# A change to a kernel

A Trainium2 kernel in raw Bass. Each change is traced through the code before it is run; then its result is given, and at the end why.

## The inputs

From the reference program:

~~~python
D_MODEL = 1024
BATCH = 1
SEQ = 1024
DEPTH = 1
GRID_W = 64
N_MEM = 256
HEAD_DIM = 64
NA_HEADS = 8
NA_WIDTH = NA_HEADS * HEAD_DIM
NA_KH = 8
NA_KW = 16
RW_HEADS = 4
RW_WIDTH = RW_HEADS * HEAD_DIM
RW_LORA_W = 64
RW_LORA_A = 64
RW_LORA_G = 128
RW_PROJ = 3 * RW_WIDTH + 2 * RW_LORA_W + 2 * RW_LORA_A + RW_LORA_G
MEM_HEADS = 4
MEM_WIDTH = MEM_HEADS * HEAD_DIM
D_MIX = NA_WIDTH + RW_WIDTH + MEM_WIDTH
P_IN = 3 * NA_WIDTH + RW_PROJ + MEM_WIDTH
MOE_GROUPS = 4
MOE_EXPERTS_PER_GROUP = 4
MOE_EXPERTS = MOE_GROUPS * MOE_EXPERTS_PER_GROUP
MOE_TOP_K = 2
MOE_D_FF = 512
MOE_BLOCK = 128
RMS_EPS = 1e-6
RW_GN_EPS = 64e-5
kernel_name = 'hybrid_natten_rwkv7_hmoe_encoder'
~~~

The reference program's inputs, by name, type and shape:

~~~text
x: float32 [1, 1024, 1024]
mem: float32 [1, 256, 1024]
attn_norm_w: float32 [1, 1024]
w_in: float32 [1, 1024, 2944]
na_q_norm_w: float32 [1, 64]
na_k_norm_w: float32 [1, 64]
na_rpb: float32 [1, 8, 15, 31]
rw_mu_prev: float32 [1, 1152]
rw_mu_next: float32 [1, 1152]
rw_w0: float32 [1, 2, 256]
rw_w2: float32 [1, 2, 64, 256]
rw_a0: float32 [1, 2, 256]
rw_a2: float32 [1, 2, 64, 256]
rw_g2: float32 [1, 128, 256]
rw_k_k: float32 [1, 256]
rw_k_a: float32 [1, 256]
rw_r_k: float32 [1, 4, 64]
rw_ln_w: float32 [1, 256]
rw_ln_b: float32 [1, 256]
mem_norm_w: float32 [1, 1024]
w_mem_kv: float32 [1, 1024, 512]
mem_q_norm_w: float32 [1, 64]
mem_k_norm_w: float32 [1, 64]
w_out: float32 [1, 1024, 1024]
ffn_norm_w: float32 [1, 1024]
moe_w_group: float32 [1, 1024, 4]
moe_b_group: float32 [1, 4]
moe_w_expert: float32 [1, 1024, 16]
moe_b_expert: float32 [1, 16]
moe_w_gate: float32 [1, 16, 1024, 512]
moe_w_up: float32 [1, 16, 1024, 512]
moe_w_down: float32 [1, 16, 512, 1024]
~~~

## The kernel

This version passes the check below. Parts that the changes do not touch are left out, as marked.

~~~python
from contextlib import ExitStack
import math
import concourse.bass as bass
from concourse import mybir
F32 = mybir.dt.float32
I32 = mybir.dt.int32
ALU = mybir.AluOpType
ACT = mybir.ActivationFunctionType
AX = mybir.AxisListType
ds = bass.ds
P = 128
D = 1024
KD = D // P
SEQ = 1024
TT = SEQ // P
NMEM = 256
HD = 64
# ... lines 18 to 21 left out
RW_PAIRS = 2
# ... lines 23 to 25 left out
CHUNK = 64
NCH = SEQ // CHUNK
# ... lines 28 to 66 left out
CCOLS = dict(ident=128, pair_ones=128, ones=128, before=128, fold=64, eps=1, gn_eps=1,
# ... lines 68 to 98 left out
S_R, S_K, S_V, S_LW, S_LA, S_LG = (C_RW + n for n in (0, 2, 4, 6, 7, 8))
S_BONUS = (S_R, S_R + 1)
UNITS = [(d, p) for d in range(2) for p in range(RW_PAIRS)]
HALVES = [(h, half) for h in range(2) for half in range(2)]
SIDE = 32
def step_chunk(i, d):
    return i if d == 0 else NCH - 1 - i
# ... lines 106 to 121 left out
    width, at, skip, run = (KEY_WIDTH[v], 0, KW // 2 - 1, KW) if v == MID else (PITCH, 1, SIDE_Q if v == LEFT else 0, KW + SIDE_Q - 1)
# ... lines 123 to 148 left out
def projection(nc, s):
    with ExitStack() as c:
        def sb(name, shape):
            return c.enter_context(nc.sbuf_tensor("pj_" + name, shape, F32))
        def sem(name):
            return c.enter_context(nc.semaphore("pj_" + name))
        F_B, F_A, F_R, F_K = range(4)
        w = sb("w", [P, 2, KD, P])
        unit = [sb(f"unit{d}", [P, NCH, 4, CHUNK]) for d in range(2)]
        qw = sb("qw", [P, 2])
        spare = sb("spare", [P, 1])
        one = sb("one", [P, 1])
        one_in = sem("one_in")
        keep = sb("keep", [P, RWC])
        ps = c.enter_context(nc.psum_tensor("pj_ps", [P, 2, 2, 512], F32))
# ... lines 164 to 192 left out
        vt = s.proj[:, S_K:S_K + 2, :].rearrange("p n (c v) -> p n c v", v=HD)
# ... lines 194 to 215 left out
        def chunks(ap):
            return ap.rearrange("p (c t) -> p c t", t=CHUNK)
# ... lines 218 to 253 left out
        def _(sp):
# ... lines 255 to 261 left out
            def store_inverses(p):
                sp.wait_ge(finished, p + 1)
                for d, src in enumerate((ti[p], am[p])):
# ... lines 265 to 276 left out
            for t, col in enumerate(ORDER[:PLAIN_TILES]):
# ... lines 278 to 314 left out
        def _(pe):
# ... lines 316 to 328 left out
            def lora_pair(w, rhs, p):
# ... lines 330 to 332 left out
                for half in range(2):
                    for d, dst in enumerate((ps_g[:, half, :], ps_n[:, half * 512:(half + 1) * 512])):
# ... lines 335 to 340 left out
            def couplings(d, p):
# ... lines 342 to 345 left out
                left, right = (F_A, F_B) if d == 0 else (F_B, F_A)
                for ch in range(NCH):
                    q0, q1 = ch % 2 * CHUNK, (ch % 2 + 1) * CHUNK
                    for h in range(2):
                        p0, p1 = h * HD, (h + 1) * HD
                        mm = pe.matmul(ps_g[q0:q1, h, ch // 2 * CHUNK:(ch // 2 + 1) * CHUNK], unit[d][p0:p1, ch, left, :], unit[d][p0:p1, ch, right, :],
                                       start=True, stop=True)
                mm.then_inc(round_done, 1)
            def turn_values(p, part):
                begin()
                for k in range(8):
                    tok = slice((part * 8 + k) * CHUNK, (part * 8 + k + 1) * CHUNK)
                    for h in range(2):
                        p0, p1 = h * HD, (h + 1) * HD
                        mm = pe.matmul(ps_g[p0:p1, h, k * HD:(k + 1) * HD], s.proj[p0:p1, S_V + p, tok], s.ident[p0:p1, p0:p1], start=True, stop=True)
# ... lines 361 to 370 left out
            def memory_keys(j):
                for k in range(KD):
                    mm = pe.matmul(ps[:, 1, 0, j * NMEM:(j + 1) * NMEM], kv_w[:, k, j * P:(j + 1) * P], memT[:, k, :], start=(k == 0), stop=(k == KD - 1))
                mm.then_inc(kv_done, 1)
            def memory_values(m):
                for k in range(KD):
                    mm = pe.matmul(ps[:, 1, 1, m * 256:(m + 1) * 256], memT[:, k, m * P:(m + 1) * P], kv_w[:, k, 256:512], start=(k == 0), stop=(k == KD - 1))
# ... lines 378 to 400 left out
            for t, half in [(0, 0), (1, 0), (0, 1), (1, 1), *((t, half) for t in range(2, C_ALL) for half in range(2))]:
# ... lines 402 to 416 left out
                for n in range(KD):
                    if (t, half, n) in between:
                        turn_rows(MEM_TILES + between[t, half, n])
                    if t < PLAIN_TILES:
                        mm = pe.matmul(ps[:, t % 2, half, :], w_tile(t)[:, n, :], s.hT[:, n, half * 512:(half + 1) * 512],
                                       start=(n == 0), stop=(n == KD - 1))
                    else:
                        b = 2 * (t - PLAIN_TILES) + half
                        mm = pe.matmul(ps[:, t % 2, half, :], s.hT[:, n, b * P:(b + 1) * P], w_v[:, n, :], start=(n == 0), stop=(n == KD - 1))
# ... lines 426 to 460 left out
        def _(act):
# ... lines 462 to 471 left out
            def exponents(d, p):
# ... lines 473 to 475 left out
                act.activation(unit[d][:, :, F_A, :], unit[d][:, :, F_A, :], ACT.Exp, scale=-DECAY)
                act.activation(unit[d][:, :, F_R, :], chunks(incl), ACT.Exp, scale=-DECAY)
                act.activation(s.ec[:, n, :], chunks(cum[d])[:, :, CHUNK - 1], ACT.Exp, scale=-DECAY).then_inc(exped_part, 1)
                act.wait_ge(exped_part, 2 * p + d + 1)
                act.activation(cum[d], incl, ACT.Exp, scale=DECAY).then_inc(exped, 1)
# ... lines 481 to 486 left out
            def gate(p):
                act.wait_ge(round_done, 13 + p)
                act.activation(s.mixT[:, 4 + p, :].rearrange("p (a n) -> p a n", a=2), ps_g[:, :, :], ACT.Copy).then_inc(taken, 1)
            def values(p, part):
                act.wait_ge(round_done, (19 if p else 15) + part)
                for h in range(2):
                    p0, p1 = h * HD, (h + 1) * HD
                    o = act.activation(vt[p0:p1, p, part * 8:(part + 1) * 8, :].rearrange("p c v -> p (c v)"), ps_g[p0:p1, h, :], ACT.Copy)
# ... lines 495 to 497 left out
            for n in range(NORM_TILES):
# ... lines 499 to 503 left out
                act.activation(spare[:, :], s.eps, ACT.Copy)
                act.activation(row_sq, raw[n], ACT.Square, accum_out=row_st[:, n, 0:1]).then_inc(row_sum, 1)
                act.wait_ge(row_sum, n + 1)
                act.activation(row_st[:, n, 1:2], row_st[:, n, 0:1], ACT.Sqrt, bias=s.eps, scale=1.0 / D).then_inc(row_std, 1)
            act.wait_ge(kv_done, 4)
            for m in range(2):
                act.activation(s.mv[:, m, :], ps[:, 1, 1, m * 256:(m + 1) * 256], ACT.Copy).then_inc(values_out, 1)
            for t, col in enumerate(ORDER):
                if item(t) is not None:
# ... lines 513 to 519 left out
                    act.activation(spare[:, :], s.eps, ACT.Copy)
# ... lines 521 to 531 left out
                if item(t) is not None:
# ... lines 533 to 537 left out
                    last = act.activation(std[:, 0:512], ps_n[:, 0:512], ACT.Sqrt, bias=s.eps, scale=1.0 / HD)
                    if ln > 512:
                        for h in range(2):
                            o, p0 = (1 - h) * HD, h * HD
                            last = act.activation(std[p0:p0 + HD, 512:], ps_n[o:o + HD, 512:], ACT.Sqrt, bias=s.eps[p0:p0 + HD, :], scale=1.0 / HD)
# ... lines 543 to 558 left out
                both = ps[:, t % 2, :, :].rearrange("p a b -> p (a b)")
                if t < RW_TILES:
                    act.wait_ge(prepared, 1)
                    act.activation(s.proj[:, col, :], both, ACT.Copy, scale=keep[:, col - C_RW:col - C_RW + 1]).then_inc(out0, 1)
                else:
# ... lines 564 to 568 left out
                    if col < C_K:
                        for R in range(2):
                            o = act.activation(s.proj[:, col, R * 512:(R + 1) * 512].rearrange("p (t r c) -> p r t c", r=SIDE_Q, c=SIDE_Q),
                                               ps[:, t % 2, R, :].rearrange("p (r t c) -> p r t c", r=SIDE_Q, c=SIDE_Q), ACT.Copy)
                        o.then_inc(plain_out, 1)
                    else:
                        act.activation(v_rows[t - PLAIN_TILES] if t >= PLAIN_TILES else s.proj[:, col, :], both, ACT.Copy).then_inc(plain_out, 1)
# ... lines 576 to 597 left out
        def _(dve):
# ... lines 599 to 604 left out
            def shifted(t):
                n = ORDER[t] - C_RW
                src, dst = ps[:, t % 2, :, :].rearrange("p a b -> p (a b)"), s.proj[:, ORDER[t], :]
# ... lines 608 to 626 left out
            def cumulate(d, p):
# ... lines 628 to 634 left out
                else:
                    total = chunks(cum[d])[:, :, CHUNK - 1:CHUNK].to_broadcast([P, NCH, CHUNK])
# ... lines 637 to 655 left out
            def mask(d, p):
# ... lines 657 to 659 left out
                for q in range(4):
                    p0, p1 = q * SIDE, (q + 1) * SIDE
                    out = dt[p0:p1, d * 16:(d + 1) * 16, :].rearrange("p (h k) j -> p h k j", h=2)
                    src = ps_g[p0:p1, :, :].rearrange("p h (k c) -> p h k c", c=CHUNK)[:, :, :, q % 2 * SIDE:(q % 2 + 1) * SIDE]
                    below = s.below[p0:p1, :].unsqueeze(1).unsqueeze(1).to_broadcast([SIDE, 2, 8, SIDE])
# ... lines 665 to 694 left out
            for n in range(1, NORM_TILES):
                norm_rows(n)
                store_rows(n - 1)
                if n == MEM_TILES + 3:
                    dve.wait_ge(kv_done, 2)
                    for j in range(2):
                        dve.tensor_copy(s.mkT[:, j, :], ps[:, 1, 0, j * NMEM:(j + 1) * NMEM]).then_inc(keys_out, 1)
            store_rows(NORM_TILES - 1)
            dve.tensor_copy(s.key_rows[:, :], s.keys)
            for n, name in enumerate(("naq_w", "mq_w")):
# ... lines 705 to 768 left out
HALF_P = P // 2
BASE = [0, 2 * HALF_P]
def attention(nc, s):
    with ExitStack() as c:
        def sb(name, shape):
            return c.enter_context(nc.sbuf_tensor(f"at_{name}", shape, F32))
        def sem(name):
            return c.enter_context(nc.semaphore(f"at_{name}"))
# ... lines 777 to 779 left out
        nothing = sb("nothing", [P, NMEM])
# ... lines 781 to 812 left out
        def values(i):
            return [n for n, (t, R, a) in enumerate(V_TILES) if t == COLUMN_ORDER[i]]
# ... lines 815 to 836 left out
        def _(pool):
# ... lines 838 to 842 left out
            for i, t in enumerate(COLUMN_ORDER):
                for m, n in enumerate(values(i)):
# ... lines 845 to 856 left out
        def _(pe):
            def scores(k):
# ... lines 859 to 861 left out
                for R in range(2):
# ... lines 863 to 865 left out
                    for h in range(2):
                        p0, p1 = h * HALF_P, (h + 1) * HALF_P
                        o0 = slot(R, h) * HALF_P
                        q = s.proj[p0:p1, (C_MQ if mem else C_Q) + j, (R * NQ + t) * HALF_P:(R * NQ + t + 1) * HALF_P]
                        if mem:
                            mm = pe.matmul(ps_s[o0:o0 + HALF_P, k % 2, R, 0:n], q, s.mkT[p0:p1, j, :], start=True, stop=True)
                        else:
                            grid = s.proj[p0:p1, C_K + j, :].rearrange("p (r c) -> p r c", c=GRID_W)
# ... lines 874 to 876 left out
            def turn(k):
                pe.wait_ge(scaled, k + 1)
                pe.wait_ge(pt_ready, k) if k else pe.wait_ge(zeroed, 2)
                for R in range(2):
                    for a in range(pieces(k, R)):
                        o0 = a % 2 * HALF_P
                        for b in range(2):
                            p0, p1 = b * HALF_P, (b + 1) * HALF_P
                            mm = pe.matmul(ps_t[o0:o0 + HALF_P, b, BASE[R] + a // 2 * HALF_P:BASE[R] + (a // 2 + 1) * HALF_P],
                                           pr(k, R)[p0:p1, k % 3, a * HALF_P:(a + 1) * HALF_P], diag[p0:p1, k % 2, R, :], start=True, stop=True)
# ... lines 887 to 917 left out
        def _(dve):
# ... lines 919 to 936 left out
            def scale(k):
# ... lines 938 to 942 left out
                dve.tensor_tensor(diag[:, k % 2, :, :], s.fold.unsqueeze(1).to_broadcast([P, 2, HALF_P]),
                                  inv[:, k % 2, :].unsqueeze(2).to_broadcast([P, 2, HALF_P]), ALU.mult).then_inc(scaled, 1)
            def store(k):
                mem, j, t = STEPS[k]
                dve.wait_ge(summed, k + 1)
                if mem:
                    out = s.mixT[:, 6 + j, :].rearrange("p (R t q) -> p R t q", R=2, t=NQ)[:, :, t, :]
                    dve.tensor_copy(out, ps_o[:, k % 2, 0:P].rearrange("p (R q) -> p R q", R=2)).then_inc(stored, 1)
                else:
                    grid = s.mixT[:, j, :].rearrange("p (R r t c) -> p R r t c", R=2, r=SIDE_Q, t=NQ)[:, :, :, t, :]
                    dve.tensor_copy(grid, ps_o[:, k % 2, 0:P].rearrange("p (R r c) -> p R r c", R=2, r=SIDE_Q)).then_inc(stored, 1)
            for x in range(N + 4):
                if x < N:
                    bias(x)
                if 1 <= x <= N:
                    scale(x - 1)
                if x >= 4:
                    store(x - 4)
        @block.scalar
        def _(act):
            for x in range(N + 2):
                if x < N:
                    for R in range(2):
                        act.wait_ge(biased, 2 * x + R + 1)
                        if x >= 3 and R == 0:
                            act.wait_ge(turned, x - 2)
                        if x == len(MEMORY_STEPS):
                            act.wait_ge(near_zeroed, R + 1)
                        n = keys_of(x, R)
                        act.activation(pr(x, R)[:, x % 3, 0:n], ssb[R][:, x % 2, 0:n], ACT.Exp, bias=nm[:, x % 2, R:R + 1], scale=-1.0,
                                       accum_out=rs[:, x % 3, R:R + 1]).then_inc(exped, 1)
                if x >= 2:
                    k = x - 2
                    act.wait_ge(turned, k + 1)
                    if k >= 2:
                        act.wait_ge(summed, k - 1)
                    cols = BASE[1] + -(-pieces(k, 1) // 2) * HALF_P
                    act.activation(ptb[:, k % 2, :, 0:cols], ps_t[:, :, 0:cols], ACT.Copy).then_inc(pt_ready, 1)
def factors(s, i, d, h, first):
    row = 4 * CHUNK
    return bass.AP(s.p_dram.tensor, ((2 * d * NCH + step_chunk(i, d)) * P + h * HD) * row + first * CHUNK,
                   [[row, HD if first else P], [NCH * P * row, 2], [1, 3 * CHUNK]])
def load_products(sp, s, i):
    for d in range(2):
        straight = s.units[i % 3][:, 2 * d:2 * d + 2, 0:3, :].rearrange("p n f t -> p n (f t)")
        sp.dma_start(straight, factors(s, i, d, 0, 0)).then_inc(s.unit_in[i % 3], 16)
def load_exchanged(pool, s, i):
    for d in range(2):
        for h in range(2):
            exchanged = s.exchanged[i % 3][(1 - h) * HD:(2 - h) * HD, 2 * d:2 * d + 2, 1:4, :].rearrange("p n f t -> p n (f t)")
            pool.dma_start(exchanged, factors(s, i, d, h, 1)).then_inc(s.exchanged_in[i % 3], 16)
def load_inverses(sp, s, i):
    for q, (h, half) in enumerate(HALVES):
        for d in range(2):
            matrix = ((d * 2 + h) * NCH + step_chunk(i, d)) * 2 + half
            src = bass.AP(s.t_dram.tensor, matrix * SIDE * SIDE, [[SIDE, SIDE], [P * SIDE * SIDE, 2], [1, SIDE]])
            sp.dma_start(s.ring[q * SIDE:(q + 1) * SIDE, i % 4, 2 * d:2 * d + 2, half * SIDE:(half + 1) * SIDE], src).then_inc(s.ring_in[i % 4], 16)
def fill_identity(pool, s, i):
    for block in (s.units[i][:, :, 3, :], s.exchanged[i][:, :, 0, :]):
        pool.tensor_copy(block, s.fold.unsqueeze(1).to_broadcast([P, len(UNITS), CHUNK])).then_inc(s.identity_in, 1)
HEADS = [(0, HD), (HD, P)]
ALTERNATE = [2 * (m % 2) + m // 2 for m in range(len(UNITS))]
def solved(d, second):
    half = d if not second else 1 - d
    return half * SIDE, [(h * HD + half * SIDE, h * HD + (half + 1) * SIDE) for h in range(2)]
def scan(nc, s):
    NU = len(UNITS)
    with ExitStack() as c:
        def sb(name, shape):
            return c.enter_context(nc.sbuf_tensor("sc_" + name, shape, F32))
        def sem(name):
            return c.enter_context(nc.semaphore("sc_" + name))
        vt = s.proj[:, S_K:S_K + 2, :].rearrange("p n (c v) -> p n c v", v=HD)
        yb = s.proj[:, 0:2, :].rearrange("p n t -> p (n t)").rearrange("p (c n v) -> p c n v", n=RW_PAIRS, v=HD)
        room = s.wd[0].rearrange("p k n -> p (k n)")
        lm = room[:, 0:12 * NU * HD].rearrange("p (b n f v) -> p b n f v", b=2, n=NU, f=6)
        room = s.wd[1].rearrange("p k n -> p (k n)")
        wu, st, stp, sq = (room[:, a * HD:b * HD] for a, b in ((0, 4 * NU), (4 * NU, 5 * NU), (5 * NU, 6 * NU), (6 * NU, 6 * NU + 4 * RW_PAIRS)))
        wu = wu.rearrange("p (n f v) -> p n f v", n=NU, f=4)
        st, stp = (t.rearrange("p (n v) -> p n v", n=NU) for t in (st, stp))
        sq = s.sq = sq.rearrange("p (b a n v) -> p b a n v", b=2, a=2, n=RW_PAIRS)
        moment = s.moment
        ps = c.enter_context(nc.psum_tensor("sc_ps", [P, 2 * NU, 512], F32))
# ... lines 1026 to 1033 stand in the diff
            return yb[:, NCH - 1 - i:i + 1:2 * i + 1 - NCH, :, :]
        def made(n):
            bank = NU + 2 * (n % 2)
            return ps[:, bank:bank + 2, n // 2 * MADE:(n // 2 + 1) * MADE]
        nc.all_engine_barrier()
        block = c.enter_context(nc.Block())
        @block.sync
        def _(sp):
            def load_piece(n):
                if n < 2 * len(ATTENTION):
                    k, half = ATTENTION[n // 2], slice(n % 2 * 512, n % 2 * 512 + 512)
                    sp.dma_start(s.w_out[:, k, half], s.inp["w_out"][k * P:(k + 1) * P, half]).then_inc(s.w_out_in, 16)
            for i in range(2, NCH):
                if i >= 3:
                    sp.wait_ge(y_sum, NU * (i - 2))
                load_products(sp, s, i)
                if i >= 4:
                    sp.wait_ge(u_sum, NU * (i - 3))
                load_inverses(sp, s, i)
                load_piece(i - 2)
        @block.gpsimd
        def _(pool):
            fill_identity(pool, s, 2)
            for i in range(2, NCH):
                if i >= 3:
                    pool.wait_ge(prods, NU * (i - 2))
                load_exchanged(pool, s, i)
        @block.tensor
        def _(pe):
            def products(i, turn):
                n = ALTERNATE[turn]
                if turn == 0:
                    pe.wait_ge(s.unit_in[i % 3], 32 * (i // 3 + 1))
                    pe.wait_ge(s.exchanged_in[i % 3], 64 * (i // 3 + 1))
                    if i < 3:
                        pe.wait_ge(s.identity_in, 2 * (i + 1))
                if i or turn >= 2:
                    pe.wait_ge(masked, i * NU + turn - 1)
                straight, exchanged = s.units[i % 3], s.exchanged[i % 3]
                for p0, p1 in HEADS:
                    pe.matmul(made(turn)[p0:p1, 0, :].rearrange("p (f t) -> p f t", f=3), straight[p0:p1, n, 0, :], straight[p0:p1, n, 1:4, :], start=True, stop=True)
                for h, (p0, p1) in enumerate(HEADS):
# ... lines 1076 to 1081 stand in the diff
            for i in range(NCH):
                f, t_inv, b = s.units[i % 3], s.ring[:, i % 4], i % 2
                for turn, n in enumerate(ALTERNATE):
                    (d, p), at = UNITS[n], i * NU + turn
                    ch = step_chunk(i, d)
                    pe.wait_ge(masked, at + 1)
                    pe.wait_ge(s_out, at + 1)
                    if i:
                        pe.wait_ge(y_out, at - NU + 1)
                    for p0, p1 in HEADS:
                        pe.matmul(ps[p0:p1, n, W:W + HD], f[p0:p1, n, 1, :], st[p0:p1, n, :], start=True, stop=False)
                    for p0, p1 in HEADS:
                        mm = pe.matmul(ps[p0:p1, n, W:W + HD], lm[p0:p1, b, n, 4, :], vt[p0:p1, p, ch, :], start=False, stop=True)
                    mm.then_inc(w_sum, 1)
                if i + 1 < NCH:
                    products(i + 1, 0)
                pe.wait_ge(s.ring_in[i % 4], 128 * (i // 4 + 1))
                for turn, n in enumerate(ALTERNATE):
                    at = i * NU + turn
                    pe.wait_ge(w_out, at + 1)
                    c0, rows = solved(UNITS[n][0], False)
                    for p0, p1 in rows:
                        mm = pe.matmul(ps[p0:p1, n, SOLVED:SOLVED + HD], t_inv[p0:p1, n, c0:c0 + SIDE], wu[p0:p1, n, 0, :], start=True, stop=True)
                    mm.then_inc(first_sum, 1)
                if i + 1 < NCH:
                    products(i + 1, 1)
                for turn, n in enumerate(ALTERNATE):
                    at = i * NU + turn
                    pe.wait_ge(first_out, at + 1)
                    c0, outs = solved(UNITS[n][0], True)
                    for (p0, p1), (o0, o1) in zip(solved(UNITS[n][0], False)[1], outs):
                        mm = pe.matmul(ps[o0:o1, n, LOW:LOW + HD], lm[p0:p1, b, n, 0, c0:c0 + SIDE], wu[p0:p1, n, 1, :], start=True, stop=True)
                    mm.then_inc(low_sum, 1)
                if i + 1 < NCH:
                    products(i + 1, 2)
                for turn, n in enumerate(ALTERNATE):
                    at = i * NU + turn
                    pe.wait_ge(low_out, at + 1)
                    c0, rows = solved(UNITS[n][0], True)
                    for p0, p1 in rows:
                        mm = pe.matmul(ps[p0:p1, n, SOLVED:SOLVED + HD], t_inv[p0:p1, n, c0:c0 + SIDE], wu[p0:p1, n, 2, :], start=True, stop=True)
# ... lines 1123 to 1139 stand in the diff
                n, at = ALTERNATE[turn], i * NU + turn
                dve.wait_ge(prods, at + 1)
                if i >= 2:
                    dve.wait_ge(y_sum, at - 2 * NU + 1)
                dve.tensor_tensor(lm[:, i % 2, n, :, :].rearrange("p (m f) c -> p m (f c)", m=2), made(turn),
                                  s.l_mask[UNITS[n][0]].rearrange("p (m x) -> p m x", m=2), ALU.mult).then_inc(masked, 1)
            def centre(i):
                at = i - FINAL + 1
                dve.wait_ge(y_out, NU * (i + 1))
                if at > 3:
                    dve.wait_ge(y_centred, 2 * (at - 3))
                dve.tensor_reduce(moment[:, i % 3, MEAN], final_y(i), AX.X, ALU.add).then_inc(y_summed, 1)
                dve.wait_ge(y_summed, at)
                for side, ch in enumerate((NCH - 1 - i, i)):
                    dve.scalar_tensor_tensor(out=yb[:, ch], in0=moment[:, i % 3, MEAN, side].unsqueeze(2).to_broadcast([P, RW_PAIRS, HD]), scalar=-1.0 / HD,
                                             in1=yb[:, ch], op0=ALU.mult, op1=ALU.add).then_inc(y_centred, 1)
            def spread(i):
                at = i - FINAL + 1
                dve.wait_ge(y_squared, at)
                if at > 3:
                    dve.wait_ge(y_rooted, at - 3)
                dve.tensor_reduce(moment[:, i % 3, VAR], sq[:, i % 2], AX.X, ALU.add).then_inc(y_spread, 1)
            def scale(i):
                at = i - FINAL + 1
                dve.wait_ge(y_rooted, at)
                if at > 3:
                    dve.wait_ge(y_scaled, at - 3)
                dve.reciprocal(moment[:, i % 3, RATE], moment[:, i % 3, ROOT]).then_inc(y_inverted, 1)
                dve.wait_ge(y_inverted, at)
                dve.wait_ge(y_centred, 2 * at)
                dve.tensor_tensor(final_y(i), final_y(i), moment[:, i % 3, RATE].unsqueeze(3).to_broadcast([P, 2, RW_PAIRS, HD]), ALU.mult).then_inc(y_scaled, 1)
            def statistics(i):
                if i - 3 >= FINAL:
                    scale(i - 3)
                if FINAL <= i - 2 < NCH:
                    spread(i - 2)
                if FINAL <= i - 1 < NCH:
                    centre(i - 1)
            dve.memset(ps[:, 0:NU, SOLVED:LOW + HD], 0.0).then_inc(cleared, 1)
            dve.memset(st[:, :, :], 0.0).then_inc(s_out, NU)
            for n in range(NU):
                mask(0, n)
            for i in range(NCH):
                statistics(i)
                if i + 1 < NCH:
                    mask(i + 1, 0)
                    mask(i + 1, 1)
                for turn, n in enumerate(ALTERNATE):
                    at = i * NU + turn
                    dve.wait_ge(low_sum, at + 1)
                    dve.tensor_tensor(wu[:, n, 2, :], ps[:, n, LOW:LOW + HD], wu[:, n, 0, :], ALU.add).then_inc(low_out, 1)
                if i + 1 < NCH:
                    mask(i + 1, 2)
                    mask(i + 1, 3)
                for turn, n in enumerate(ALTERNATE):
                    (d, p), at = UNITS[n], i * NU + turn
                    ch = step_chunk(i, d)
                    dve.wait_ge(y_sum, at + 1)
                    dve.wait_ge(pre_scaled, at + 1)
                    dve.scalar_tensor_tensor(out=st[:, n, :], in0=ps[:, n, STATE:STATE + HD], scalar=s.ec[:, n, ch:ch + 1], in1=stp[:, n, :],
                                             op0=ALU.mult, op1=ALU.add).then_inc(s_out, 1)
                    if i < NCH // 2:
                        dve.tensor_copy(yb[:, ch, p, :], ps[:, n, Y:Y + HD]).then_inc(y_out, 1)
                    else:
                        dve.tensor_tensor(yb[:, ch, p, :], ps[:, n, Y:Y + HD], yb[:, ch, p, :], ALU.add).then_inc(y_out, 1)
        @block.scalar
        def _(act):
            def square(i):
                at = i - FINAL + 1
                act.wait_ge(y_centred, 2 * at)
                if at > 2:
                    act.wait_ge(y_spread, at - 2)
                act.activation(sq[:, i % 2], final_y(i), ACT.Square).then_inc(y_squared, 1)
            def root(i):
                at = i - FINAL + 1
                act.wait_ge(y_spread, at)
                if at > 3:
                    act.wait_ge(y_inverted, at - 3)
                act.activation(moment[:, i % 3, ROOT], moment[:, i % 3, VAR], ACT.Sqrt, bias=s.gn_eps, scale=1.0 / HD).then_inc(y_rooted, 1)
            def statistics(i):
                if FINAL <= i - 2 < NCH:
                    root(i - 2)
                if FINAL <= i - 1 < NCH:
# ... lines 1223 to 1236 stand in the diff
                statistics(i)
MEAN, VAR, ROOT, RATE = range(4)
FINAL = NCH // 2
ATTENTION, RWKV = (0, 1, 2, 3, 6, 7), (4, 5)
EARLY = 2
def out_products(pe, s, t, half, chunks):
    for k in chunks:
        mm = pe.matmul(s.ps_out[:, t % 2, half * 512:(half + 1) * 512], s.mixT[:, k, t * P:(t + 1) * P],
                       s.w_out[:, k, half * 512:(half + 1) * 512], start=(k == ATTENTION[0]), stop=(k == RWKV[-1]))
    return mm
def rwkv_out(nc, s):
    with ExitStack() as c:
        def sem(name):
            return c.enter_context(nc.semaphore("ro_" + name))
        yt = s.proj[:, 10:12, :]
        pair_ps = [c.enter_context(nc.psum_tensor(f"ro_ps{p}", [P, SEQ], F32)) for p in range(RW_PAIRS)]
        turned, stored, bonus, with_v, joined = (sem(n) for n in ("turned", "stored", "bonus", "with_v", "joined"))
        summed, centred, squared, spread, rooted, inverted, scaled = (
            sem(n) for n in ("summed", "centred", "squared", "spread", "rooted", "inverted", "scaled"))
        LAST = NCH - 1
        def final_y(i):
            return yb[:, NCH - 1 - i:i + 1:2 * i + 1 - NCH, :, :]
        block = c.enter_context(nc.Block())
        yb = s.proj[:, 0:2, :].rearrange("p n t -> p (n t)").rearrange("p (c n v) -> p c n v", n=RW_PAIRS, v=HD)
        @block.sync
        def _(sp):
            for k in RWKV:
                sp.dma_start(s.w_out[:, k, :], s.inp["w_out"][k * P:(k + 1) * P, :]).then_inc(s.w_late_in, 16)
            for t in range(TT):
                sp.dma_start(s.x1[:, t, :], s.inp["x"][t * P:(t + 1) * P, :]).then_inc(s.x1_in[t // 2], 16)
        @block.tensor
# ... lines 1268 to 1275 stand in the diff
                for half in range(2):
                    mm = pe.matmul(pair_ps[p][:, half * 512:(half + 1) * 512], s.pair_ones, s.proj[:, S_BONUS[p], half * 512:(half + 1) * 512], start=True, stop=True)
                mm.then_inc(bonus, 1)
            pe.wait_ge(s.w_out_in, 16 * 2 * len(ATTENTION))
            out_products(pe, s, 0, 0, ATTENTION)
            pe.wait_ge(scaled, 3)
            for p in range(RW_PAIRS):
                turn(p)
            out_products(pe, s, 0, 1, ATTENTION)
            bonus_sums(0)
            out_products(pe, s, 1, 0, ATTENTION)
            bonus_sums(1)
            out_products(pe, s, 1, 1, ATTENTION)
        @block.scalar
        def _(act):
            act.wait_ge(centred, 2)
            act.activation(s.sq[:, LAST % 2], final_y(LAST), ACT.Square).then_inc(squared, 1)
            for n, i in enumerate((LAST - 1, LAST)):
                act.wait_ge(spread, n + 1)
                act.activation(s.moment[:, i % 3, ROOT], s.moment[:, i % 3, VAR], ACT.Sqrt, bias=s.gn_eps, scale=1.0 / HD).then_inc(rooted, 1)
            for p in range(RW_PAIRS):
                act.wait_ge(turned, p + 1)
                act.activation(yt[:, p, :], pair_ps[p][:, :], ACT.Identity, scale=s.par("ln_w", 2)[:, p:p + 1], bias=s.par("ln_b", 2)[:, p:p + 1]).then_inc(stored, 1)
        @block.vector
        def _(dve):
            def scale(i, count):
                dve.reciprocal(s.moment[:, i % 3, RATE], s.moment[:, i % 3, ROOT]).then_inc(inverted, 1)
                dve.wait_ge(inverted, count)
                dve.tensor_tensor(final_y(i), final_y(i), s.moment[:, i % 3, RATE].unsqueeze(3).to_broadcast([P, 2, RW_PAIRS, HD]), ALU.mult).then_inc(scaled, 1)
            dve.tensor_reduce(s.moment[:, LAST % 3, MEAN], final_y(LAST), AX.X, ALU.add).then_inc(summed, 1)
            dve.wait_ge(summed, 1)
            for side, ch in enumerate((0, LAST)):
                dve.scalar_tensor_tensor(out=yb[:, ch], in0=s.moment[:, LAST % 3, MEAN, side].unsqueeze(2).to_broadcast([P, RW_PAIRS, HD]), scalar=-1.0 / HD,
                                         in1=yb[:, ch], op0=ALU.mult, op1=ALU.add).then_inc(centred, 1)
            dve.tensor_reduce(s.moment[:, (LAST - 1) % 3, VAR], s.sq[:, (LAST - 1) % 2], AX.X, ALU.add).then_inc(spread, 1)
            scale(LAST - 2, 1)
            dve.wait_ge(squared, 1)
            dve.tensor_reduce(s.moment[:, LAST % 3, VAR], s.sq[:, LAST % 2], AX.X, ALU.add).then_inc(spread, 1)
            dve.wait_ge(rooted, 1)
            scale(LAST - 1, 2)
            dve.wait_ge(rooted, 2)
            dve.wait_ge(centred, 2)
            scale(LAST, 3)
            for p in range(RW_PAIRS):
                v = s.proj[:, S_V + p, :]
                dve.wait_ge(bonus, p + 1)
                dve.tensor_tensor(v, pair_ps[p][:, :], v, ALU.mult).then_inc(with_v, 1)
                dve.wait_ge(with_v, p + 1)
                dve.wait_ge(stored, p + 1)
                dve.tensor_tensor(yt[:, p, :], yt[:, p, :], v, ALU.add).then_inc(joined, 1)
                dve.wait_ge(joined, p + 1)
                dve.tensor_tensor(s.mixT[:, 4 + p, :], yt[:, p, :], s.mixT[:, 4 + p, :], ALU.mult)
def interleaved(row, k):
    return row.rearrange("t (p k) -> t k p", k=k)
def by_run(row, k):
    return row.rearrange("t (k p) -> t k p", k=k)
PAIRS = TT // 2
HALF_K = (range(0, KD // 2), range(KD // 2, KD))
def router_tensors(nc, c):
    def sb(name, shape, dt=F32):
        return c.enter_context(nc.sbuf_tensor("op_" + name, shape, dt))
    t = {n: sb(n, [P, 2]) for n in ("gmax", "gmin", "den", "m1", "m2", "e2")}
    t.update({n: sb(n, [P, 2, 4]) for n in ("t4", "t4b", "goh", "sel")})
    t.update(br=sb("br", [P, NG + NE]), st=sb("st", [P, 2, 4]), lg=sb("lg", [P, TT, NG + NE]), t44=sb("t44", [P, 2, 4, 4]),
             eoh=sb("eoh", [P, 2, 2, 4]), both=sb("both", [P, 2, NE]), rank=sb("rank", [P, 2, NE]), t16=sb("t16", [P, 2, 2, NE]),
             unused=sb("unused", [P, 16, ENTRY], I32), entry=sb("entry", [P, TT, 2, ENTRY], I32), wt=sb("wt", [P, 2, TT]),
             slot=sb("slot", [P, 2, TT], I32))
    return t
def out_projection_router(nc, s):
    with ExitStack() as c:
        def sem(name):
            return s.stage_sems.enter_context(nc.semaphore("op_" + name))
        sq, wf = s.proj[:, 0, :], s.proj[:, 1, :]
        h = s.proj[:, 10:12, :]
        hT = s.proj[:, 12:14, :].rearrange("p a (k t) -> p a k t", k=KD)
        wr = s.proj[:, C_ALL - 1, 0:KD * (NG + NE)].rearrange("p (k n) -> p k n", k=KD)
        spare = s.proj[:, C_ALL - 1, 160:512]
        rate, nearest = (spare[:, n * TT:(n + 1) * TT] for n in range(2))
        slotf = spare[:, 32:48].rearrange("p (k t) -> p k t", k=2)
        places = spare[:, 48:48 + P]
        pick = s.expert_x[:, 0, :].rearrange("p (t n) -> p t n", t=TT)
        br, st, lg, gmax, gmin, den, m1, m2, e2v = (s.op[n] for n in ("br", "st", "lg", "gmax", "gmin", "den", "m1", "m2", "e2"))
        t4, t4b, goh, sel, t44, eoh, both, rank, t16 = (s.op[n] for n in ("t4", "t4b", "goh", "sel", "t44", "eoh", "both", "rank", "t16"))
# ... lines 1359 to 1481 left out
        def _(dve):
# ... lines 1483 to 1596 left out
            def invert(t):
                dve.wait_ge(rooted, t + 1)
                dve.reciprocal(rate[:, t:t + 1], st[:, t % 2, 1:2]).then_inc(inverted, 1)
# ... lines 1600 to 1654 left out
        def _(act):
# ... lines 1656 to 1660 left out
            def square(t):
# ... lines 1662 to 1666 left out
                act.activation(sq[:, :], s.x1[:, t, :], ACT.Square, accum_out=st[:, t % 2, 0:1]).then_inc(summed, 1)
                act.wait_ge(summed, t + 1)
                act.activation(st[:, t % 2, 1:2], st[:, t % 2, 0:1], ACT.Sqrt, bias=s.eps, scale=1.0 / D).then_inc(rooted, 1)
            def copy(q):
                if q >= 2:
                    act.wait_ge(logits, q - 1)
                for part in range(2):
                    act.wait_ge(turned, 2 * q + part + 1)
                    k = slice(HALF_K[part][0], HALF_K[part][-1] + 1)
                    act.activation(hT[:, q % 2, k, :].rearrange("p a b -> p (a b)"), pt[:, k, :].rearrange("p a b -> p (a b)"), ACT.Copy).then_inc(copied, 1)
# ... lines 1677 to 1687 left out
def expert_loads(s, e, g, u, turned="e (p k) f -> e p k f"):
# ... lines 1689 to 1692 left out
    return (load(s.wg[g], "moe_w_gate", turned, s.wg_in[g]), load(s.wu[g], "moe_w_up", turned, s.wu_in[g]),
# ... lines 1694 to 1697 left out
def experts(nc, s):
    with ExitStack() as c:
        def sb(name, shape, dt=F32):
            return c.enter_context(nc.sbuf_tensor("ex_" + name, shape, dt))
        def sem(name):
            return c.enter_context(nc.semaphore("ex_" + name))
# ... lines 1704 to 1731 left out
        py = c.enter_context(nc.psum_tensor("ex_py", [P, 2, 512], F32))
        pyr = c.enter_context(nc.psum_tensor("ex_pyr", [P, 512], F32))
        wg, wu, wd = s.wg, s.wu, s.wd
# ... lines 1735 to 1940 left out
        def _(pe):
# ... lines 1942 to 2018 left out
            for e in range(NE):
# ... lines 2020 to 2040 left out
                for j in range(KD):
# ... lines 2042 to 2045 left out
                    mm = pe.matmul(pu[:, :], xT[:, u, j, :], wu[g][:, j, :], start=(j == 0), stop=(j == KD - 1))
# ... lines 2047 to 2052 left out
                if e >= FIRST_ROOM:
# ... lines 2054 to 2060 left out
                    products(pu, wu[g]).then_inc(upped, 1)
# ... lines 2062 to 2071 left out
            def block_of_rows(b, i, third, turn):
# ... lines 2073 to 2081 left out
                gate_or_up_rows(pu, wu[g]).then_inc(upped, 1)
# ... lines 2083 to 2096 left out
        def _(act):
            def finish(e):
# ... lines 2099 to 2101 left out
                act.activation(hT[:, :, :].rearrange("p a b -> p (a b)"), ph[:, :], ACT.Copy).then_inc(h_copied, 1)
            def finish_room(q):
# ... lines 2104 to 2107 left out
                act.activation(hoT[:, 0:n], ph[:, 0:n], ACT.Copy).then_inc(ho_copied, 1)
# ... lines 2109 to 2136 left out
            def block_of_rows(b, i, third, turn):
# ... lines 2138 to 2142 left out
                act.activation(hoT[:, :], ph[:, 0:256], ACT.Copy).then_inc(ho_copied, 1)
            overflow(act, block_of_rows)
            loads = [act.value_load(s.blk[0:1, 2 * NOV + 1 + u:2 * NOV + 2 + u], min_val=0, max_val=TURNED) for u in range(2)]
            for u in range(2):
                act.wait_ge(wd_in[u], loads[u] * 16 + 16 * (NE // 2))
                act.activation(sg[:, u:u + 1], sg[:, u:u + 1], ACT.Copy)
# ... lines 2149 to 2257 left out
def hybrid_layer(nc, inp, consts, params, out):
# ... lines 2259 to 2269 left out
    s.p_dram = dram("products", (4, NCH, P, 4 * CHUNK))
# ... lines 2271 to 2279 left out
    s.ident, s.pair_ones, s.ones, s.before, s.fold = (const(n) for n in ("ident", "pair_ones", "ones", "before", "fold"))
# ... lines 2281 to 2283 left out
    with top:
# ... lines 2285 to 2299 left out
        s.proj = top.enter_context(nc.sbuf_tensor("proj", [P, C_ALL, SEQ], F32))
        s.units, s.exchanged = ([s.proj[:, t, :].rearrange("p (n f c) -> p n f c", n=len(UNITS), f=4) for t in tiles]
                                for tiles in ((S_LW, S_LA, C_Q + 2), (C_MQ, C_ALL - 1, C_Q + 3)))
        s.ring = s.proj[:, S_LG, :].rearrange("p (u n c) -> p u n c", u=4, n=len(UNITS))
        s.ec = top.enter_context(nc.sbuf_tensor("ec", [P, 4, NCH], F32))
# ... lines 2305 to 2317 left out
        s.count = top.enter_context(nc.sbuf_tensor("count", [P, NE], F32))
# ... lines 2319 to 2322 left out
        wd = top.enter_context(nc.sbuf_tensor("wd", [P, 2, KF, D], F32))
        s.wg = [weights(s.proj[:, 14:18, :]), weights(s.mixT[:, 0:4, :]), weights(s.proj[:, 6:10, :])]
        s.wu = [weights(s.proj[:, 18:22, :]), weights(s.mixT[:, 4:8, :]), weights(s.proj[:, 10:14, :])]
# ... lines 2326 to 2332 left out
        s.w_out = c_mix.enter_context(nc.sbuf_tensor("w_out", [P, KD, D], F32))
# ... lines 2334 to 2349 left out
def constants(np):
# ... lines 2351 to 2358 left out
    put("fold", i % HD == np.arange(HD)[None, :])
    put("eps", RMS_EPS)
    put("gn_eps", GN_EPS)
    row, col = np.arange(P)[:, None] % HD, np.arange(HD)[None, :]
    apart = row // SIDE != col // SIDE
    whole = np.ones((P, 2 * HD), bool)
    for name, before in (("f", lambda a, b: a < b), ("b", lambda a, b: a > b)):
# ... lines 2366 to 2373 left out
    for n, (t, R, a) in enumerate(V_TILES):
# ... lines 2375 to 2380 left out
_INS = ['x', 'mem', 'w_in', 'na_rpb', 'rw_w2', 'rw_a2', 'rw_g2', 'w_mem_kv', 'w_out', 'ffn_norm_w', 'moe_w_group',
# ... lines 2382 to 2410 left out
~~~

## The check

Each version is built for the chip and then run in the instruction-level simulator with its race detector on. The run must end, and the outputs must be finite and agree with the reference within bounds. A version can fail by a data race, a semaphore race, a deadlock, NaN or inf, wrong values, a read of memory that it has not written, or a refusal by the build. The simulator fills memory that was never written with NaN and refuses most reads of bytes that still belong to an earlier tile.

## Change 1, to the kernel above

~~~diff
--- before.py
+++ after.py
@@ -1026,8 +1026,8 @@
         MADE = 3 * CHUNK
         W, SOLVED, LOW, Y, STATE = (HD * n for n in range(5))
         prods, masked, pre_scaled, cleared = (sem(n) for n in ("products", "masked", "pre_scaled", "cleared"))
-        w_sum, w_out, first_sum, first_out, low_sum, low_out, u_sum, u_out, y_sum, y_out, s_out = (
-            sem(n) for n in ("w_sum", "w_out", "first_sum", "first_out", "low_sum", "low_out", "u_sum", "u_out", "y_sum", "y_out", "s_out"))
+        w_sum, w_out, first_sum, first_out, low_sum, low_out, u_sum, u_out, state_sum, y_sum, y_out, s_out = (
+            sem(n) for n in ("w_sum", "w_out", "first_sum", "first_out", "low_sum", "low_out", "u_sum", "u_out", "state_sum", "y_sum", "y_out", "s_out"))
         y_summed, y_centred, y_squared, y_spread, y_rooted, y_inverted, y_scaled = (
             sem("y_" + n) for n in ("summed", "centred", "squared", "spread", "rooted", "inverted", "scaled"))
         def final_y(i):
@@ -1076,6 +1076,28 @@
                     q0, q1 = HEADS[1 - h]
                     mm = pe.matmul(made(turn)[p0:p1, 1, :].rearrange("p (f t) -> p f t", f=3), exchanged[q0:q1, n, 3, :], exchanged[q0:q1, n, 0:3, :], start=True, stop=True)
                 mm.then_inc(prods, 1)
+            def state(i, turn, m):
+                n = ALTERNATE[turn]
+                d, p = UNITS[n]
+                if m == 0:
+                    pe.wait_ge(u_out, i * NU + turn + 1)
+                right = (wu[:, n, 3, :], vt[:, p, step_chunk(i, d), :])[m]
+                for p0, p1 in HEADS:
+                    mm = pe.matmul(ps[p0:p1, n, STATE:STATE + HD], lm[p0:p1, i % 2, n, 2 + m, :], right[p0:p1, :], start=(m == 0), stop=(m == 1))
+                if m == 1:
+                    mm.then_inc(state_sum, 1)
+            def output(i, turn, m):
+                n = ALTERNATE[turn]
+                d, p = UNITS[n]
+                left, right = ((s.units[i % 3][:, n, 2, :], st[:, n, :]), (lm[:, i % 2, n, 1, :], wu[:, n, 3, :]),
+                               (lm[:, i % 2, n, 5, :], vt[:, p, step_chunk(i, d), :]))[m]
+                if m == 0:
+                    pe.wait_ge(state_sum, i * NU + turn + 1)
+                for h, (p0, p1) in enumerate(HEADS):
+                    q0, q1 = HEADS[1 - h]
+                    mm = pe.matmul(ps[q0:q1, n, Y:Y + HD], left[p0:p1, :], right[p0:p1, :], start=(m == 0), stop=(m == 2))
+                if m == 2:
+                    mm.then_inc(y_sum, 1)
             for n in range(NU):
                 products(0, n)
             pe.wait_ge(cleared, 1)
@@ -1123,17 +1145,12 @@
                     mm.then_inc(u_sum, 1)
                 if i + 1 < NCH:
                     products(i + 1, 3)
-                for turn, n in enumerate(ALTERNATE):
-                    (d, p), at = UNITS[n], i * NU + turn
-                    ch = step_chunk(i, d)
-                    pe.wait_ge(u_out, at + 1)
-                    for m, right in enumerate((wu[:, n, 3, :], vt[:, p, ch, :])):
-                        for p0, p1 in HEADS:
-                            pe.matmul(ps[p0:p1, n, STATE:STATE + HD], lm[p0:p1, b, n, 2 + m, :], right[p0:p1, :], start=(m == 0), stop=(m == 1))
-                    for m, (left, right) in enumerate(((f[:, n, 2, :], st[:, n, :]), (lm[:, b, n, 1, :], wu[:, n, 3, :]), (lm[:, b, n, 5, :], vt[:, p, ch, :]))):
-                        for p0, p1 in HEADS:
-                            mm = pe.matmul(ps[p0:p1, n, Y:Y + HD], left[p0:p1, :], right[p0:p1, :], start=(m == 0), stop=(m == 2))
-                    mm.then_inc(y_sum, 1)
+                for turn in range(NU + 1):
+                    for m in range(3):
+                        if turn < NU and m < 2:
+                            state(i, turn, m)
+                        if turn:
+                            output(i, turn - 1, m)
         @block.vector
         def _(dve):
             def mask(i, turn):
@@ -1223,14 +1240,15 @@
                     square(i - 1)
             for i in range(NCH):
                 for turn, n in enumerate(ALTERNATE):
-                    d, at = UNITS[n][0], i * NU + turn
-                    act.wait_ge(s_out, at + 1)
-                    act.activation(stp[:, n, :], st[:, n, :], ACT.Copy, scale=s.ec[:, n, step_chunk(i, d):step_chunk(i, d) + 1]).then_inc(pre_scaled, 1)
-                    act.wait_ge(w_sum, at + 1)
+                    act.wait_ge(w_sum, i * NU + turn + 1)
                     act.activation(wu[:, n, 0, :], ps[:, n, W:W + HD], ACT.Copy).then_inc(w_out, 1)
                 for turn, n in enumerate(ALTERNATE):
                     act.wait_ge(first_sum, i * NU + turn + 1)
                     act.activation(wu[:, n, 1, :], ps[:, n, SOLVED:SOLVED + HD], ACT.Copy, scale=-1.0).then_inc(first_out, 1)
+                for turn, n in enumerate(ALTERNATE):
+                    d, at = UNITS[n][0], i * NU + turn
+                    act.wait_ge(s_out, at + 1)
+                    act.activation(stp[:, n, :], st[:, n, :], ACT.Copy, scale=s.ec[:, n, step_chunk(i, d):step_chunk(i, d) + 1]).then_inc(pre_scaled, 1)
                 for turn, n in enumerate(ALTERNATE):
                     act.wait_ge(u_sum, i * NU + turn + 1)
                     act.activation(wu[:, n, 3, :], ps[:, n, SOLVED:SOLVED + HD], ACT.Copy, scale=-1.0).then_inc(u_out, 1)
@@ -1268,8 +1286,9 @@
         def _(pe):
             def turn(p):
                 for i in range(NCH):
-                    for p0, p1 in HEADS:
-                        mm = pe.matmul(pair_ps[p][p0:p1, i * CHUNK:(i + 1) * CHUNK], yb[p0:p1, i, p, :], s.fold[p0:p1, :], start=True, stop=True)
+                    for h, (p0, p1) in enumerate(HEADS):
+                        q0, q1 = HEADS[1 - h]
+                        mm = pe.matmul(pair_ps[p][p0:p1, i * CHUNK:(i + 1) * CHUNK], yb[q0:q1, i, p, :], s.fold[q0:q1, :], start=True, stop=True)
                 mm.then_inc(turned, 1)
             def bonus_sums(p):
                 pe.wait_ge(stored, p + 1)
~~~

### Trace

1. The diff, in order.
- Hunk 1: new semaphore `state_sum` in `scan`.
- Hunk 2: PE helpers `state` (writes `ps[p0:p1, n, STATE:STATE+HD]`, waits `u_out`, increments `state_sum`) and `output` (reads operands at `p0:p1`, writes `ps[q0:q1, n, Y:Y+HD]`, the other head's partitions; waits `state_sum`, increments `y_sum`).
- Hunk 3: the old state/Y loop becomes a pipelined loop over `turn` in 0..4 and `m` in 0..2.
- Hunk 4: on ScalarE, the `s_out` wait and the `stp` copy move from the `w_sum` loop to a loop after the `first_sum` loop.
- Hunk 5: `rwkv_out.turn` reads `yb[q0:q1]` and `s.fold[q0:q1]`, and writes `pair_ps[p][p0:p1]`.

2. PE order for one `i`, NU = 4, `ALTERNATE` = [0, 2, 1, 3]. S is `state`, O is `output`, arguments (turn, m).
- turn 0: S(0,0), S(0,1), all bank 0.
- turn 1: S(1,0), O(0,0), S(1,1), O(0,1), O(0,2), with S in bank 2 and O in bank 0.
- turn 2: S in bank 1, O in bank 2. turn 3: S in bank 3, O in bank 1.
- turn 4: O(3,0..2) in bank 3.
Each `[.., n, :]` row is 512 fp32, one bank. `state_sum` and `y_sum` each rise 4 per `i`, in turn order, to 64 at i = 15. O(turn,0) waits `state_sum >= 4i+turn+1`, which is raised by S(turn,1), issued one turn earlier. At i = 0 it needs 1, and at i = 15, turn 3 it needs 64. Every wait is reachable, and one engine does all the incrementing.

3. Written-bits. Does a `start=True` clear the bits of an open group? The Trainium skill, PSUM — Partial Sum Buffer, states that a first matmul clears the bits over its whole bank on the quadrants it writes. In bank n the STATE group closes at S(.,1) before O(.,0) starts. Only bits are cleared, so the STATE data stays for VectorE. Interleaved S matmuls sit in another bank (0/2, 2/1, 1/3). In O(.,0), h = 0 starts partitions 64–127 and h = 1 starts 0–63, disjoint quadrants, so the second start leaves the first group's bits. m = 1, 2 accumulate on the same quadrants and columns 192–255.

4. Row tiles in one bank. The same page warns that different row tiles may not write one bank × quadrant together. In bank n, quadrants 0–1, STATE is written from operand rows 0–63. Y is now written there from rows 64–127.
- STATE then Y: `pe.wait_ge(state_sum, i * NU + turn + 1)` holds O(.,0) until S(.,1) completes. The increment sits on the last matmul, and the Trainium skill, TensorE: Matmul & The Clock Gate, states that matmuls start and end in program order, so it covers the earlier three.
- Y then the next chunk's W (rows 0–63 into quadrants 0–1): W waits `y_out >= at - NU + 1`, and `y_out` follows `dve.wait_ge(y_sum, at + 1)`.
- Inside O, each quadrant is written by one row tile only (row 0 into 64–127, row 64 into 0–63).

5. Other engines on bank n while O writes it. ScalarE's last read of bank n in chunk i is the `u_out` copy, waited by S(.,0). VectorE's LOW read raises `low_out`, waited before the second SOLVED matmul. VectorE reads STATE and Y only after `y_sum >= at + 1`. ScalarE's next read follows `w_sum` of chunk i+1, which is behind `y_out`. Bank n therefore has one engine at a time.

6. Does `y_sum` still cover what its waiters assume? `load_products` waits `y_sum >= 4(i-2)`, all four turns of chunk i−3, and the last `units[i % 3]` read is O(3,0), before the increment on O(3,2). `mask` waits `y_sum >= at - 8 + 1` before rewriting `lm[:, i % 2, n]`. For i = 2, turn 0 that is 1, raised by O(0,2) of chunk 0. S(0,·) and O(0,·), the last readers of `lm[:, 0, 0]`, are no later in program order. The same mapping holds for each turn.

7. The read of `st` in O(.,0). The removed block carried only the `u_out` wait, now in `state`. `st[:, n]` was written with `s_out`, and PE waited `s_out >= at + 1` in the W loop of the same chunk. VectorE overwrites it only after `y_sum >= at + 1` and `pre_scaled >= at + 1`. O and the `stp` copy are done by then.

8. ScalarE after hunk 4: w copies, first copies, `stp` copies, u copies.
- `stp` write against VectorE's read of it in chunk i−1: that read is the instruction that raises `s_out`. The memset gives 4, so chunk i−1, turn t brings it to 4 + 4(i−1) + t + 1 = at + 1, which is the kept wait.
- `wu[:, n, 0]` lost the `s_out` wait in front of it. Its earlier readers are PE's first SOLVED and VectorE's LOW add of chunk i−1. The write waits `w_sum >= at + 1`, whose matmuls follow PE's waits on `low_out` (chunk i−1) and on `s_out`. The order arrives through `w_sum`.
- Cycle? `pre_scaled` needs `first_sum` of chunk i and `s_out` from chunk i−1. VectorE waits for it only in the last loop of chunk i, after `low_out` and `masked` are raised. PE's `u_out` needs `u_sum` alone beyond that. At i = 0 `s_out` is 4 from the memset. The dependencies all point backward.

9. Values. `lhsT.T @ rhs` with `left[p0:p1]` of 64 columns gives 64 output partitions holding tokens, with v on the free axis. Head h's Y now lands on partitions of head 1−h. VectorE copies all 128 partitions into `yb`, and both directions swap alike, so the add for i ≥ 8 joins matching heads. `centre`, `spread` and `scale` reduce along `AX.X` per partition with constant `1/HD` and `gn_eps`, so they do not depend on which head a partition holds. In `turn`, output 0–63 reads `yb[64:128]`, which holds head 0, times `s.fold[64:128]`. `fold` is `i % HD == arange(HD)`, the 64×64 identity on both halves. The swap is undone before `ln_w`, `ln_b` and the bonus apply.

10. Legality and banks in `turn`. `lhsT` and `rhs` both start at `q0`, and the output starts at `p0`, both in {0, 64}. These are allowed tile positions, with row taken from the operands and column from the output. Within `turn(p)` each quadrant has one row tile. `bonus_sums` writes the same banks later behind `pe.wait_ge(stored, p + 1)`, which follows `turned`. `turn` keeps its `scaled >= 3` wait and reads the same `yb` bytes. One extra semaphore is live only inside `scan`; the total cannot be formed from the printed lines.

11. Weighing. No step reached a failure: counts match, accumulation groups open at the same time stay in separate banks or quadrants, and the head swap is reversed in `turn`. The riskiest new access is the crossed Y write into `ps[q0:q1, n]` right after STATE from the other row tile, closed by `pe.wait_ge(state_sum, i * NU + turn + 1)` before it and the `y_out` wait after it. The version is expected to pass.

Verdict before the run: it passes the check (chance of passing: 90 in 100).

### Result

The version passed the check. It also gave the right result on a Trainium2 chip.

## Why change 1 passed

A near version failed with a data race:

~~~text
PsumBankConflict: PSUM bank conflict (core 0): PE WRITE(sc_ps) and the earlier PE WRITE(sc_ps) both use PSUM bank 0, partitions 64-95, and nothing orders them: the earlier instruction is PE instruction #2222 and engine PE is only synchronized with PE instructions through #2210. PSUM collision: two Tensor Engine matmuls from different row tiles (stationary operands at SBUF partitions 64 and 0, tiling mode 64x64) write the same PSUM bank quadrant (partitions 64-127 and 64-127) without ordering. The PE array runs different row tiles of one tiling mode concurrently; on trn2 this is NRT error 1004 (PSUM_COLLISION) at 4 or more fp32 columns per matmul and silently wrong sums at 1-2 columns.
[cut]
~~~

From that version to this one:

~~~diff
--- before.py
+++ after.py
@@ -1027,6 +1027,6 @@
         W, SOLVED, LOW, Y, STATE = (HD * n for n in range(5))
         prods, masked, pre_scaled, cleared = (sem(n) for n in ("products", "masked", "pre_scaled", "cleared"))
-        w_sum, w_out, first_sum, first_out, low_sum, low_out, u_sum, u_out, y_sum, y_out, s_out = (
-            sem(n) for n in ("w_sum", "w_out", "first_sum", "first_out", "low_sum", "low_out", "u_sum", "u_out", "y_sum", "y_out", "s_out"))
+        w_sum, w_out, first_sum, first_out, low_sum, low_out, u_sum, u_out, state_sum, y_sum, y_out, s_out = (
+            sem(n) for n in ("w_sum", "w_out", "first_sum", "first_out", "low_sum", "low_out", "u_sum", "u_out", "state_sum", "y_sum", "y_out", "s_out"))
         y_summed, y_centred, y_squared, y_spread, y_rooted, y_inverted, y_scaled = (
             sem("y_" + n) for n in ("summed", "centred", "squared", "spread", "rooted", "inverted", "scaled"))
@@ -1084,5 +1084,7 @@
                 right = (wu[:, n, 3, :], vt[:, p, step_chunk(i, d), :])[m]
                 for p0, p1 in HEADS:
-                    pe.matmul(ps[p0:p1, n, STATE:STATE + HD], lm[p0:p1, i % 2, n, 2 + m, :], right[p0:p1, :], start=(m == 0), stop=(m == 1))
+                    mm = pe.matmul(ps[p0:p1, n, STATE:STATE + HD], lm[p0:p1, i % 2, n, 2 + m, :], right[p0:p1, :], start=(m == 0), stop=(m == 1))
+                if m == 1:
+                    mm.then_inc(state_sum, 1)
             def output(i, turn, m):
                 n = ALTERNATE[turn]
@@ -1090,4 +1092,6 @@
                 left, right = ((s.units[i % 3][:, n, 2, :], st[:, n, :]), (lm[:, i % 2, n, 1, :], wu[:, n, 3, :]),
                                (lm[:, i % 2, n, 5, :], vt[:, p, step_chunk(i, d), :]))[m]
+                if m == 0:
+                    pe.wait_ge(state_sum, i * NU + turn + 1)
                 for h, (p0, p1) in enumerate(HEADS):
                     q0, q1 = HEADS[1 - h]
~~~

The weak spot is the crossed write in `output`. It reads operands at `p0:p1` and writes `ps[q0:q1, n, Y:Y + HD]`, in the bank that `state` has just written at `ps[p0:p1, n, STATE:STATE + HD]`. Partitions 64-127 of bank n thus get STATE from the row tile at partition 64 and Y from the row tile at partition 0. Before the change both came from the same row tile, so queue order was enough.

The deciding rule is in the Trainium skill, PSUM — Partial Sum Buffer, and in the message: different row tiles may not write one bank × quadrant together, and software must order them.

`mm.then_inc(state_sum, 1)` on the last `state` matmul and `pe.wait_ge(state_sum, i * NU + turn + 1)` before the first `output` matmul give that order.

The near version lacks both lines. Its message names bank 0, partitions 64-95, and stationary operands at partitions 64 and 0. The earlier write is #2222, with PE synchronized only through #2210. The pair is the last `state` matmul for n = 0 (second head, m = 1) and the first `output` matmul for n = 0. The count of matmuls fits: the `u_out` wait of turn 1 reaches back only to the matmul that raises `u_sum` for turn 1, and 12 matmuls follow that one up to this `state` matmul (4 into `SOLVED`, 4 in `products(i + 1, 3)`, 4 in `state`), as from #2210 to #2222. The two `state` matmuls into bank 2 that sit between them order nothing. The message gives error 1004 at 4 or more columns, and these matmuls write 64. The near version on a chip: not run.

The trace in hindsight. Step 4 decided it: it saw STATE and Y entering one quadrant from different row tiles and closed the risk with the `state_sum` wait, which the near version lacks.

Step 9 has one false phrase: "`centre`, `spread` and `scale` reduce along `AX.X`". Only `centre` and `spread` reduce; `scale` does a reciprocal and a multiply, and `gn_eps` enters in ScalarE's `root`. All act per partition, so the conclusion stands.

Step 10 left the semaphore total open because of left-out lines; the build accepted the extra semaphore. The right result on the chip confirms that `turn` undoes the head swap.

To carry over. When a change moves a matmul's PSUM output to other partitions than its operands, list per bank × quadrant which row tile writes it before and after. Check that every switch of row tile in one bank × quadrant, within one tiling mode, has a semaphore wait that covers the earlier matmul's completion, or an explicit drain.
